# Start-up of the first feed-forward block: input load queue, order of norm operands and squares, and timing of the parameter and constant loads

A Trainium2 kernel in Tile, reviewed for correctness before it was run.

## The reference

~~~python
import jax, jax.numpy as jnp
from jax import lax
import numpy as np
D_MODEL = 1024
BATCH = 1
SEQ = 256
DEPTH = 2
D_MIX = D_MODEL
HEAD_DIM = 64
N_FOX_HEADS = 4
N_GMLP_GROUPS = 4
N_NSA_HEADS = 4
N_NSA_KV = 1
N_POOL_GROUPS = 4
W_FOX = N_FOX_HEADS * HEAD_DIM
W_GMLP = N_GMLP_GROUPS * HEAD_DIM
W_NSA = N_NSA_HEADS * HEAD_DIM
W_POOL = N_POOL_GROUPS * HEAD_DIM
W_NSA_KV = N_NSA_KV * HEAD_DIM
IN_SPLITS = (W_FOX, W_FOX, W_FOX, N_FOX_HEADS, W_GMLP, W_GMLP, W_NSA, W_NSA_KV, W_NSA_KV, W_NSA_KV, W_NSA_KV, W_NSA_KV, W_NSA_KV, 3 * N_NSA_HEADS, W_POOL)
N_IN = 3 * W_FOX + N_FOX_HEADS + 2 * W_GMLP + W_NSA + 6 * W_NSA_KV + 3 * N_NSA_HEADS + W_POOL
D_FF = 2816
ROPE_THETA = 500000.0
ROPE_DIM = HEAD_DIM // 4
Q_BLOCK = 128
NSA_Q_BLOCK = 64
GMLP_CHUNK = 128
CMP_LEN = 32
CMP_STRIDE = 16
CMP_HIDDEN = 256
SEL_LEN = 64
SEL_TOP = 16
WINDOW = 512
POOL_SIZES = (2, 4, 8, 16)
FFN_RES_WEIGHT = 0.5
EPS = 1e-6
NEG_INF = -1e30
SEL_FORCE = 1e3
kernel_name = 'hybrid_fox_gmlp_nsa_pool_macaron'
F32 = jnp.float32
def rms_norm(x, g):
    xf = x.astype(F32)
    y = xf * lax.rsqrt(jnp.mean(xf * xf, axis=-1, keepdims=True) + EPS)
    return (y * g.astype(F32)).astype(x.dtype)
def swiglu_ffn(x, g, w1, w3, w2):
    h = rms_norm(x, g)
    return (jax.nn.silu(h @ w1) * (h @ w3)) @ w2
def rope_partial(x, pos):
    half = ROPE_DIM // 2
    inv = ROPE_THETA ** (-jnp.arange(half, dtype=F32) * 2.0 / ROPE_DIM)
    ang = pos.astype(F32)[:, None] * inv[None, :]
    cos = jnp.cos(ang)[:, None, :].astype(x.dtype)
    sin = jnp.sin(ang)[:, None, :].astype(x.dtype)
    x1 = x[..., :half]
    x2 = x[..., half:ROPE_DIM]
    return jnp.concatenate([x1 * cos - x2 * sin, x2 * cos + x1 * sin, x[..., ROPE_DIM:]], axis=-1)
def split_mixing_columns(p):
    offs = []
    acc = 0
    for s in IN_SPLITS[:-1]:
        acc += s
        offs.append(acc)
    return jnp.split(p, offs, axis=-1)
def fox_mixer(q, k, v, f_logit, f_bias, g_q, g_k):
    B, T, H, Dh = q.shape
    q = rms_norm(q, g_q)
    k = rms_norm(k, g_k)
    log_f = jax.nn.log_sigmoid((f_logit + f_bias).astype(F32))
    c = jnp.cumsum(log_f, axis=1).transpose(0, 2, 1)
    scale = Dh ** -0.5
    kpos = jnp.arange(T)
    def block(i):
        t0 = i * Q_BLOCK
        q_i = lax.dynamic_slice_in_dim(q, t0, Q_BLOCK, axis=1)
        c_i = lax.dynamic_slice_in_dim(c, t0, Q_BLOCK, axis=2)
        s = jnp.einsum('bqhd,bshd->bhqs', q_i, k).astype(F32) * scale
        s = s + c_i[..., :, None] - c[:, :, None, :]
        qpos = t0 + jnp.arange(Q_BLOCK)
        s = jnp.where(kpos[None, :] <= qpos[:, None], s, NEG_INF)
        p = jax.nn.softmax(s, axis=-1).astype(v.dtype)
        return jnp.einsum('bhqs,bshd->bqhd', p, v)
    o = lax.map(block, jnp.arange(T // Q_BLOCK))
    return o.transpose(1, 0, 2, 3, 4).reshape(B, T, H * Dh)
def gmlp_mixer(u, v, g_v, w_s, b_s):
    B, T, W = u.shape
    G = N_GMLP_GROUPS
    Dg = W // G
    C = GMLP_CHUNK
    u = jax.nn.gelu(u)
    v = rms_norm(jax.nn.gelu(v).reshape(B, T, G, Dg), g_v.reshape(G, Dg))
    vc = v.reshape(B, T // C, C, G, Dg)
    w = w_s * jnp.tril(jnp.ones((C, C), w_s.dtype))
    s = jnp.einsum('gts,bcsgd->bctgd', w, vc) + b_s.T[:, :, None]
    return u * s.reshape(B, T, W)
def compress_kv(kv, pos_emb, w1, w2):
    B, T, Hk, Dh = kv.shape
    nc = (T - CMP_LEN) // CMP_STRIDE + 1
    idx = jnp.arange(nc)[:, None] * CMP_STRIDE + jnp.arange(CMP_LEN)[None, :]
    blocks = kv[:, idx] + pos_emb[None, None, :, None, :]
    flat = blocks.transpose(0, 1, 3, 2, 4).reshape(B, nc, Hk, CMP_LEN * Dh)
    return jax.nn.gelu(flat @ w1) @ w2
def cmp_to_sel_overlap(nc, nsel):
    cs = np.arange(nc) * CMP_STRIDE
    ce = cs + CMP_LEN
    ss = np.arange(nsel) * SEL_LEN
    se = ss + SEL_LEN
    ov = np.clip(np.minimum(ce[:, None], se[None, :]) - np.maximum(cs[:, None], ss[None, :]), 0, None)
    return jnp.asarray(ov / CMP_LEN, dtype=F32)
def nsa_mixer(q, kc, vc, ks, vs, kw, vw, gate_logit, gate_b, g_q, g_kc, g_ks, g_kw,
              pos_k, k_w1, k_w2, pos_v, v_w1, v_w2):
    B, T = q.shape[:2]
    H, Hk, Dh = N_NSA_HEADS, N_NSA_KV, HEAD_DIM
    Hg = H // Hk
    Qb = NSA_Q_BLOCK
    scale = Dh ** -0.5
    pos = jnp.arange(T)
    q = rope_partial(rms_norm(q.reshape(B, T, H, Dh), g_q), pos).reshape(B, T, Hk, Hg, Dh)
    kc, vc, ks, vs, kw, vw = [a.reshape(B, T, Hk, Dh) for a in (kc, vc, ks, vs, kw, vw)]
    nc = (T - CMP_LEN) // CMP_STRIDE + 1
    cmp_end = jnp.arange(nc) * CMP_STRIDE + CMP_LEN - 1
    k_cmp = rope_partial(rms_norm(compress_kv(kc, pos_k, k_w1, k_w2), g_kc), cmp_end)
    v_cmp = compress_kv(vc, pos_v, v_w1, v_w2)
    s = jnp.einsum('btghd,bngd->bghtn', q, k_cmp).astype(F32) * scale
    m_cmp = cmp_end[None, :] <= pos[:, None]
    p_cmp = jnp.where(m_cmp, jax.nn.softmax(jnp.where(m_cmp, s, NEG_INF), axis=-1), 0.0)
    o_cmp = jnp.einsum('bghtn,bngd->btghd', p_cmp.astype(v_cmp.dtype), v_cmp)
    nsel = T // SEL_LEN
    n_top = min(SEL_TOP, nsel)
    imp = jnp.einsum('bghtn,nj->bgtj', p_cmp, cmp_to_sel_overlap(nc, nsel))
    blk = jnp.arange(nsel)[None, :]
    cur = (pos // SEL_LEN)[:, None]
    forced = ((blk == 0) | (blk == cur) | (blk == cur - 1)).astype(F32)
    imp = jnp.where(blk <= cur, imp + SEL_FORCE * forced, NEG_INF)
    top_val, top_idx = lax.top_k(imp, n_top)
    top_ok = top_val > NEG_INF * 0.5
    ks = rope_partial(rms_norm(ks, g_ks), pos)
    ks_blocks = ks.reshape(B, nsel, SEL_LEN, Hk, Dh).transpose(0, 3, 1, 2, 4)
    vs_blocks = vs.reshape(B, nsel, SEL_LEN, Hk, Dh).transpose(0, 3, 1, 2, 4)
    kw_pad = jnp.pad(rope_partial(rms_norm(kw, g_kw), pos), ((0, 0), (WINDOW, 0), (0, 0), (0, 0)))
    vw_pad = jnp.pad(vw, ((0, 0), (WINDOW, 0), (0, 0), (0, 0)))
    bi = jnp.arange(B)[:, None, None, None]
    gi = jnp.arange(Hk)[None, :, None, None]
    m_len = n_top * SEL_LEN
    def block(i):
        t0 = i * Qb
        q_i = lax.dynamic_slice_in_dim(q, t0, Qb, axis=1)
        t_i = t0 + jnp.arange(Qb)
        idx = lax.dynamic_slice_in_dim(top_idx, t0, Qb, axis=2)
        ok = lax.dynamic_slice_in_dim(top_ok, t0, Qb, axis=2)
        k_g = ks_blocks[bi, gi, idx].reshape(B, Hk, Qb, m_len, Dh)
        v_g = vs_blocks[bi, gi, idx].reshape(B, Hk, Qb, m_len, Dh)
        kpos = (idx[..., None] * SEL_LEN + jnp.arange(SEL_LEN)).reshape(B, Hk, Qb, m_len)
        m_s = jnp.repeat(ok, SEL_LEN, axis=-1) & (kpos <= t_i[None, None, :, None])
        s = jnp.einsum('bqghd,bgqmd->bghqm', q_i, k_g).astype(F32) * scale
        p = jax.nn.softmax(jnp.where(m_s[:, :, None], s, NEG_INF), axis=-1)
        o_s = jnp.einsum('bghqm,bgqmd->bqghd', p.astype(v_g.dtype), v_g)
        kw_i = lax.dynamic_slice_in_dim(kw_pad, t0, WINDOW + Qb, axis=1)
        vw_i = lax.dynamic_slice_in_dim(vw_pad, t0, WINDOW + Qb, axis=1)
        wpos = t0 - WINDOW + jnp.arange(WINDOW + Qb)
        d = t_i[:, None] - wpos[None, :]
        m_w = (d >= 0) & (d < WINDOW) & (wpos[None, :] >= 0)
        s = jnp.einsum('bqghd,bsgd->bghqs', q_i, kw_i).astype(F32) * scale
        p = jax.nn.softmax(jnp.where(m_w, s, NEG_INF), axis=-1)
        o_w = jnp.einsum('bghqs,bsgd->bqghd', p.astype(vw_i.dtype), vw_i)
        return o_s, o_w
    o_s, o_w = lax.map(block, jnp.arange(T // Qb))
    o_s = o_s.transpose(1, 0, 2, 3, 4, 5).reshape(B, T, Hk, Hg, Dh)
    o_w = o_w.transpose(1, 0, 2, 3, 4, 5).reshape(B, T, Hk, Hg, Dh)
    g = jax.nn.sigmoid((gate_logit + gate_b).astype(F32)).astype(q.dtype).reshape(B, T, Hk, Hg, 3)
    o = g[..., 0:1] * o_cmp + g[..., 1:2] * o_s + g[..., 2:3] * o_w
    return o.reshape(B, T, H * Dh)
def pool_mixer(z, w_p, scale):
    B, T, W = z.shape
    G = N_POOL_GROUPS
    Dg = W // G
    zf = z.astype(F32)
    cs = jnp.cumsum(zf, axis=1)
    cs = jnp.concatenate([jnp.zeros_like(cs[:, :1]), cs], axis=1)
    win = jnp.repeat(jnp.array(POOL_SIZES, jnp.int32), Dg)
    t = jnp.arange(T)[:, None]
    lo = jnp.maximum(t + 1 - win[None, :], 0)
    lo_sum = jnp.take_along_axis(cs, jnp.broadcast_to(lo[None], (B, T, W)), axis=1)
    cnt = jnp.minimum(t + 1, win[None, :]).astype(F32)
    pooled = ((cs[:, 1:] - lo_sum) / cnt - zf).astype(z.dtype).reshape(B, T, G, Dg)
    y = jnp.einsum('btgd,gde->btge', pooled, w_p)
    return y.reshape(B, T, W) * scale
def setup_inputs(seed: int = 0) -> dict:
    key = jax.random.key(seed)
    ks = list(jax.random.split(key, 40))
    L = DEPTH
    def nrm(shape, scale):
        return jax.random.normal(ks.pop(), shape, F32) * scale
    def gain(shape):
        return 1.0 + 0.02 * jax.random.normal(ks.pop(), shape, F32)
    return {
        'x': nrm((BATCH, SEQ, D_MODEL), 1.0),
        'ffn1_norm': gain((L, D_MODEL)),
        'ffn1_w1': nrm((L, D_MODEL, D_FF), D_MODEL ** -0.5),
        'ffn1_w3': nrm((L, D_MODEL, D_FF), D_MODEL ** -0.5),
        'ffn1_w2': nrm((L, D_FF, D_MODEL), D_FF ** -0.5),
        'mix_norm': gain((L, D_MODEL)),
        'w_in': nrm((L, D_MODEL, N_IN), D_MODEL ** -0.5),
        'w_out': nrm((L, D_MIX, D_MODEL), D_MIX ** -0.5),
        'fox_f_bias': jax.random.uniform(ks.pop(), (L, N_FOX_HEADS), F32, 1.0, 4.0),
        'fox_q_norm': gain((L, HEAD_DIM)),
        'fox_k_norm': gain((L, HEAD_DIM)),
        'gmlp_v_norm': gain((L, W_GMLP)),
        'gmlp_w_s': nrm((L, N_GMLP_GROUPS, GMLP_CHUNK, GMLP_CHUNK), GMLP_CHUNK ** -0.5),
        'gmlp_b_s': gain((L, N_GMLP_GROUPS, GMLP_CHUNK)),
        'nsa_q_norm': gain((L, HEAD_DIM)),
        'nsa_kc_norm': gain((L, HEAD_DIM)),
        'nsa_ks_norm': gain((L, HEAD_DIM)),
        'nsa_kw_norm': gain((L, HEAD_DIM)),
        'nsa_cmp_pos_k': nrm((L, CMP_LEN, HEAD_DIM), 0.1),
        'nsa_cmp_k_w1': nrm((L, CMP_LEN * HEAD_DIM, CMP_HIDDEN), (CMP_LEN * HEAD_DIM) ** -0.5),
        'nsa_cmp_k_w2': nrm((L, CMP_HIDDEN, HEAD_DIM), CMP_HIDDEN ** -0.5),
        'nsa_cmp_pos_v': nrm((L, CMP_LEN, HEAD_DIM), 0.1),
        'nsa_cmp_v_w1': nrm((L, CMP_LEN * HEAD_DIM, CMP_HIDDEN), (CMP_LEN * HEAD_DIM) ** -0.5),
        'nsa_cmp_v_w2': nrm((L, CMP_HIDDEN, HEAD_DIM), CMP_HIDDEN ** -0.5),
        'nsa_gate_bias': nrm((L, 3 * N_NSA_HEADS), 0.02),
        'pool_w': nrm((L, N_POOL_GROUPS, W_POOL // N_POOL_GROUPS, W_POOL // N_POOL_GROUPS), (W_POOL // N_POOL_GROUPS) ** -0.5),
        'pool_scale': gain((L, W_POOL)),
        'ffn2_norm': gain((L, D_MODEL)),
        'ffn2_w1': nrm((L, D_MODEL, D_FF), D_MODEL ** -0.5),
        'ffn2_w3': nrm((L, D_MODEL, D_FF), D_MODEL ** -0.5),
        'ffn2_w2': nrm((L, D_FF, D_MODEL), D_FF ** -0.5),
    }
def reference(x, ffn1_norm, ffn1_w1, ffn1_w3, ffn1_w2, mix_norm, w_in, w_out,
              fox_f_bias, fox_q_norm, fox_k_norm, gmlp_v_norm, gmlp_w_s, gmlp_b_s,
              nsa_q_norm, nsa_kc_norm, nsa_ks_norm, nsa_kw_norm,
              nsa_cmp_pos_k, nsa_cmp_k_w1, nsa_cmp_k_w2, nsa_cmp_pos_v, nsa_cmp_v_w1, nsa_cmp_v_w2,
              nsa_gate_bias, pool_w, pool_scale, ffn2_norm, ffn2_w1, ffn2_w3, ffn2_w2):
    B, T, _ = x.shape
    for l in range(DEPTH):
        x = x + FFN_RES_WEIGHT * swiglu_ffn(x, ffn1_norm[l], ffn1_w1[l], ffn1_w3[l], ffn1_w2[l])
        h = rms_norm(x, mix_norm[l])
        (fq, fk, fv, ff, gu, gv, nq, nkc, nvc, nks, nvs, nkw, nvw, ng, pz) = split_mixing_columns(h @ w_in[l])
        fshape = (B, T, N_FOX_HEADS, HEAD_DIM)
        o_a = fox_mixer(fq.reshape(fshape), fk.reshape(fshape), fv.reshape(fshape), ff,
                        fox_f_bias[l], fox_q_norm[l], fox_k_norm[l])
        o_b = gmlp_mixer(gu, gv, gmlp_v_norm[l], gmlp_w_s[l], gmlp_b_s[l])
        o_c = nsa_mixer(nq, nkc, nvc, nks, nvs, nkw, nvw, ng, nsa_gate_bias[l],
                        nsa_q_norm[l], nsa_kc_norm[l], nsa_ks_norm[l], nsa_kw_norm[l],
                        nsa_cmp_pos_k[l], nsa_cmp_k_w1[l], nsa_cmp_k_w2[l],
                        nsa_cmp_pos_v[l], nsa_cmp_v_w1[l], nsa_cmp_v_w2[l])
        o_d = pool_mixer(pz, pool_w[l], pool_scale[l])
        x = x + jnp.concatenate([o_a, o_b, o_c, o_d], axis=-1) @ w_out[l]
        x = x + FFN_RES_WEIGHT * swiglu_ffn(x, ffn2_norm[l], ffn2_w1[l], ffn2_w3[l], ffn2_w2[l])
    return x
_first_inputs = setup_inputs
def setup_inputs(seed=0):
    import zlib
    import numpy as np
    out = dict(_first_inputs(seed))
    spreads = {}
    factors = {'ffn1_norm': 4.836,
     'mix_norm': 3.369,
     'fox_q_norm': 8.0,
     'fox_k_norm': 8.0,
     'gmlp_v_norm': 8.0,
     'gmlp_b_s': 7.553,
     'nsa_q_norm': 8.0,
     'nsa_kc_norm': 8.0,
     'nsa_ks_norm': 8.0,
     'nsa_kw_norm': 8.0,
     'nsa_cmp_pos_k': 8.0,
     'nsa_cmp_pos_v': 3.397,
     'nsa_gate_bias': 8.0,
     'pool_scale': 5.659,
     'ffn2_norm': 6.221}
    for name, (base, spread) in spreads.items():
        noise = np.random.default_rng([zlib.crc32(name.encode()), seed]).standard_normal(out[name].shape)
        drawn = base * np.exp(spread * noise) if base else spread * noise
        out[name] = __import__('jax').numpy.asarray(drawn.astype(out[name].dtype))
    for name, factor in factors.items():
        out[name] = (out[name] * factor).astype(out[name].dtype)
    return out
_narrow_inputs = setup_inputs
def setup_inputs(seed=0):
    out = dict(_narrow_inputs(seed))
    wider = {'gmlp_v_norm': 4.0,
     'gmlp_b_s': 3.02,
     'nsa_kc_norm': 12.0,
     'nsa_ks_norm': 3.89,
     'nsa_kw_norm': 4.22,
     'nsa_cmp_pos_v': 7.01,
     'nsa_gate_bias': 12.0,
     'pool_scale': 3.02}
    for name, times in wider.items():
        mean = out[name].mean()
        out[name] = (mean + times * (out[name] - mean)).astype(out[name].dtype)
    return out
_drawn_inputs = setup_inputs
def setup_inputs(seed=0):
    import zlib
    import numpy as np
    out = dict(_drawn_inputs(seed))
    spreads = {}
    factors = {}
    for name, (base, spread) in spreads.items():
        noise = np.random.default_rng([zlib.crc32(name.encode()), seed]).standard_normal(out[name].shape)
        drawn = base * np.exp(spread * noise) if base else spread * noise
        out[name] = __import__('jax').numpy.asarray(drawn.astype(out[name].dtype))
    for name, factor in factors.items():
        out[name] = (out[name] * factor).astype(out[name].dtype)
    return out
~~~

## The kernel before

This version passed the check below.

Parts that the change does not touch are left out, as marked.

~~~python
from types import SimpleNamespace
import numpy as np
import concourse.bass as bass
import concourse.tile as tile
from concourse import mybir
from concourse._compat import with_exitstack
F32 = mybir.dt.float32
F32R = mybir.dt.float32r
AF = mybir.ActivationFunctionType
ALU = mybir.AluOpType
AX = mybir.AxisListType
PSUM = bass.MemoryType.PSUM
L = 2
T = 256
D = 1024
DFF = 2816
NM = DFF // 128
EPS = 1e-6
NEG = -1e30
NC = 15
NTILES = 35
_COLS = {}
_o = 0
for _n, _w in (("fq", 256), ("fk", 256), ("fv", 256), ("ff", 4), ("gu", 256), ("gv", 256), ("nq", 256),
               ("kc", 64), ("vc", 64), ("ks", 64), ("vs", 64), ("kw", 64), ("vw", 64), ("ng", 12), ("pz", 256)):
    _COLS[_n] = (_o, _w)
    _o += _w
NIN = _o
_GROUPS = {"A": ("kc", "vc", "gv"), "B": ("nq", "ks", "kw"), "D": ("fv", "vs", "vw", "ff", "ng"), "C": ("fq", "fk")}
_GW = {g: sum(_COLS[n][1] for n in ns) for g, ns in _GROUPS.items()}
_KORD = (2, 3, 6, 7, 4, 5, 0, 1)
def _offsets(items):
    at, o = {}, 0
    for n, w in items:
        at[n] = (o, w)
        o += w
    return at, o
_PAR, _NPAR = _offsets((("mix_g", 8), ("ffn2_g", 8), ("fgq", 1), ("fgk", 1), ("ngain", 384),
                        ("gvn", 256), ("bs", 256), ("bias16", 16), ("pos", 32), ("pscale", 2), ("kcn", 64),
                        ("cw2", 256), ("wsT", 512), ("pw", 256)))
_CON, _NCON = _offsets((("mask", 256),
                        ("rope", 64), ("crope", 32), ("cmask", 32), ("crow", 2), ("eighth", 14),
                        ("band", 1088), ("stack", 16)))
@with_exitstack
def tile_macaron(ctx, tc, xT, g0, const0, consts, params, w13, w2, wA, wB, wD, wC, wE, wcmp, wo, out):
    nc = tc.nc
    def pool(name, bufs, **kw):
        return ctx.enter_context(tc.tile_pool(name=name, bufs=bufs, **kw))
    const = pool("const", 1)
    raws = pool("raw", 3)
    spl = pool("spl", 4)
    wk = pool("wk", 2)
    at = pool("at", 6)
    w1p = pool("w1p", 1)
    tiles = pool("tiles", NTILES)
    banks = pool("banks", 8, space=PSUM)
    def bank_a():
        a = banks.tile([128, 512], F32, name="a", tag="bank")
        return a
    def bank_h():
        h = banks.tile([128, 512], F32, name="h", tag="bank")
        return h
    def s2():
        s = tiles.tile([128, 512], F32, name="s", tag="tile")
        return s
    def halves(s):
        return s.rearrange("p (a n) -> p a n", a=2)
    def split(src, n, cuts=4, loads=1):
        h = spl.tile([128, 2048], F32R)
        lo = spl.tile([128, 2048], F32R)
        r = raws.tile([128, 2048], F32)
        def part(a, b):
            nc.sync.dma_start(r[:, a:b], src[:, a:b])
            for i in range(a, b, n // cuts):
                c = slice(i, min(i + n // cuts, b))
                nc.scalar.activation(h[:, c], r[:, c], AF.Copy)
                nc.vector.tensor_tensor(lo[:, c], r[:, c], h[:, c].bitcast(F32), op=ALU.subtract)
        for i in range(loads):
            part(n * i // loads, n * (i + 1) // loads)
        return (h[:, :n], lo[:, :n]) if loads else (h[:, :n], lo[:, :n], part)
    def split_scaled(src, scale, n=T):
        hl = tiles.tile([128, 2 * n], F32R, name="hl", tag="tile")
        th, tl = hl[:, :n], hl[:, n:]
        if scale is None:
            nc.scalar.activation(th, src, AF.Copy)
            nc.vector.tensor_tensor(tl, src, th.bitcast(F32), op=ALU.subtract)
        else:
            nc.scalar.activation(th, src, AF.Copy, scale=scale)
            nc.vector.scalar_tensor_tensor(tl, src, scale, th.bitcast(F32), op0=ALU.mult, op1=ALU.subtract)
        return th, tl, hl
    def mm3(o, wgt, mov, start, stop):
        nc.tensor.matmul(o, wgt[0], mov[0], start=start, stop=False)
        nc.tensor.matmul(o, wgt[0], mov[1], start=False, stop=False)
        return nc.tensor.matmul(o, wgt[1], mov[0], start=False, stop=stop)
    def mm2(o, wgt, mov, start, stop):
        nc.tensor.matmul(o, wgt[0], mov[2], start=start, stop=False)
        return nc.tensor.matmul(o[:, :T], wgt[1], mov[0], start=False, stop=stop)
    nc.scalar.preload_act_table_set("silu_and_others")
    idle = s2()[:, 0:256]
    nc.vector.memset(idle, 0.0)
    hot = bank_h()
    for _ in range(5):
        nc.tensor.matmul(hot[:, :256], idle[:, :128], idle, start=True, stop=True)
    g0t = const.tile([128, 8 * L], F32)
    x = const.tile([128, 8, T], F32)
    c0t = const.tile([128, 384], F32)
    cst = const.tile([128, _NCON], F32)
    ident, tri1 = c0t[:, 0:128], c0t[:, 128:384]
    tri, ones = tri1[:, 0:128], tri1[:, 128:256]
    def C(name, p=128):
        o, w = _CON[name]
        return cst[0:p, o:o + w]
    mhalf = const.tile([128, 16], F32)
    nc.vector.memset(mhalf, -0.5)
    mask = C("mask")
    nkz = const.tile([128, 2, 2, 256], F32)
    fkz = const.tile([128, 2, 2, 256], F32)
    kcz = const.tile([128, 2, 16], F32)
    vbd = const.tile([128, 2, 128], F32)
    pcm = const.tile([128, 8, 32], F32)
    for tl0 in (nkz, fkz, kcz, vbd, pcm):
        nc.gpsimd.memset(tl0, 0.0)
    rope = C("rope").rearrange("p (a t c) -> p a t c", a=2, t=2)
    def inv_rms(ss, n, width, p=128):
        ms = wk.tile([128, 16], F32)
        nc.gpsimd.tensor_scalar(ms[:p, :width], ss, 1.0 / n, EPS, op0=ALU.mult, op1=ALU.add)
        iv = wk.tile([128, 16], F32)
        nc.gpsimd.tensor_tensor(iv[:p, :width], ms[:p, :width], mhalf[:p, :width], op=ALU.pow)
        return iv[:p, :width]
    class Norm:
        def __init__(self, gain, on_pool=False):
            self.gain, self.xs, self.sq, self.on_pool = gain, [], [], on_pool
        def chunk(self, k):
            self.xs.append(split_scaled(x[:, k, :], self.gain[:, k:k + 1]))
            if k % 2:
                j = s2()
                xk = x[:, k - 1:k + 1, :].rearrange("p a n -> p (a n)")
                if self.on_pool:
                    nc.gpsimd.tensor_tensor(j, xk, xk, op=ALU.mult)
                else:
                    nc.scalar.activation(j, xk, AF.Square)
                self.sq.append(j)
            if k % 4 == 3:
                b, a = self.sq.pop(), self.sq.pop()
                nc.gpsimd.tensor_tensor(a, a, b, op=ALU.add)
                self.sq.append(a)
        def rstd(self):
            a, b = self.sq
            nc.gpsimd.tensor_tensor(a, a, b, op=ALU.add)
            nc.gpsimd.tensor_tensor(a[:, 0:T], a[:, 0:T], a[:, T:2 * T], op=ALU.add)
            p = bank_h()
            for t in range(2):
                nc.tensor.matmul(p[:, t:t + 1], a[:, 128 * t:128 * t + 128], ones[:, 0:1], start=True, stop=True)
            ms = wk.tile([128, 2], F32)
            nc.vector.tensor_scalar(ms, p[:, 0:2], 1.0 / D, EPS, op0=ALU.mult, op1=ALU.add)
            rs = wk.tile([128, 2], F32)
            nc.gpsimd.tensor_tensor(rs, ms, mhalf[:, 0:2], op=ALU.pow)
            return rs
    def finish(k, accs, factor, norm):
        for acc in accs:
            nc.vector.scalar_tensor_tensor(x[:, k, :], acc, factor, x[:, k, :], op0=ALU.mult, op1=ALU.add)
        if norm is not None:
            norm.chunk(k)
        else:
            nc.sync.dma_start(out[:, k, :], x[:, k, :])
    def bcast_rows(rstd):
        p = bank_h()
        for t in range(2):
            nc.tensor.transpose(p[:, 128 * t:128 * t + 128], rstd[:, t:t + 1].to_broadcast([128, 128]), ident)
        rb = wk.tile([128, T], F32)
        nc.vector.tensor_copy(rb, p[:, :T])
        return rb
    def ffn(l, f, norm, gain, at_step):
        first = norm is None
        if first:
            norm = Norm(g0t, True)
        w13s, hid, w2s, st = {}, {}, {}, {}
        def up_products(m, k):
            h, lo = w13s[m]
            for j in range(2):
                c = slice(256 * k + 128 * j, 256 * k + 128 * j + 128)
                ins = mm2(st[m][j], (h[:, c], lo[:, c]), norm.xs[k], k == 0, k == 7)
            return ins
        def up_first():
            parts = []
            for m in range(2):
                st[m] = [bank_h(), bank_h()]
                h, lo, part = split(w13[l, f, m], 2048, loads=0)
                w13s[m] = h, lo
                parts.append(part)
            for a, b in ((0, 1), (1, 2), (2, 4), (4, 6), (6, 8)):
                nc.sync.dma_start(x[:, a:b, :], xT[:, a:b, :])
                if a == 0:
                    nc.sync.dma_start(g0t, g0)
                for k in range(a, b):
                    norm.chunk(k)
                for part in parts:
                    part(256 * a, 256 * b)
                for k in range(a, b):
                    for m in range(2):
                        up_products(m, k)
            for fn in at_step.get(1, ()):
                fn()
        def up(m, mid=None):
            w13s[m] = split(w13[l, f, m], 2048, cuts=4 if m < 3 else 2, loads=2 if first and m == 2 else 1)
            for fn in at_step.get(m, ()):
                fn()
            st[m] = [bank_h(), bank_h()]
            for k in range(8):
                ins = up_products(m, k)
                if k == (1 if first else 3) and mid is not None:
                    with tc.issue_after(ins.ins):
                        mid()
        def act(m):
            hr = halves(s2())
            for j in range(2):
                nc.scalar.activation(hr[:, j, :], st[m][j][:, T:], AF.Copy)
                nc.vector.tensor_tensor(hr[:, j, :], st[m][j][:, :T], hr[:, j, :], op=ALU.add)
            nc.vector.tensor_tensor(hr, hr, st["rb"].unsqueeze(1).to_broadcast([128, 2, T]), op=ALU.mult)
            gt = hr[:, 0, :]
            nc.scalar.activation(gt, gt, AF.Silu)
            nc.vector.tensor_tensor(gt, gt, hr[:, 1, :], op=ALU.mult)
            hid[m] = split_scaled(gt, None)
        def w2_slot(i):
            w2s[i] = split(w2[l, f, i], 2048, cuts=2)
        def down(c):
            acc = bank_a()
            for m in range(NM):
                i, o = divmod(NM * c + m, 16)
                if i not in w2s:
                    w2_slot(i)
                s = slice(128 * o, 128 * o + 128)
                mm2(acc, (w2s[i][0][:, s], w2s[i][1][:, s]), hid[m], m == 0, m == NM - 1)
            return halves(acc)
        def rows():
            st["rb"] = bcast_rows(st["rstd"])
            act(0)
            act(1)
        for m in range(NM):
            if not (first and m < 2):
                up(m, rows if m == 2 else None)
            elif m == 0:
                up_first()
            if m == 1:
                st["rstd"] = norm.rstd()
            if m > 1:
                act(m)
        nxt = None if gain is None else Norm(gain)
        for c in range(8):
            acc = down(c)
            finish(c, (acc[:, 0, :], acc[:, 1, :]), 0.5, nxt)
        return nxt
    def mixer(l, norm, par):
        def Pm(name, p=128):
            o, w = _PAR[name]
            return par[0:p, o:o + w]
        xs = norm.xs
        oT = {}
        e = SimpleNamespace()
        def scales():
            e.rstd = norm.rstd()
            rs8 = wk.tile([128, 2, 14], F32)
            for t in range(2):
                nc.gpsimd.tensor_scalar(rs8[:, t, :], C("eighth"), e.rstd[:, t:t + 1], None, op0=ALU.mult)
            e.rs8 = rs8
        def project(wg, n):
            ps = [bank_a(), bank_a()]
            for q in range(2):
                h, lo = split(wg[q], 4 * n)
                for kk in range(4):
                    k = 4 * q + kk
                    s = slice(n * kk, n * kk + n)
                    for t in range(2):
                        tok = slice(128 * t, 128 * t + 128)
                        mm3(ps[t][:, :n], (xs[k][0][:, tok], xs[k][1][:, tok]), (h[:, s], lo[:, s]), k == 0, k == 7)
            return ps
        def head_scales(ps, nh, width, col):
            hs = wk.tile([128, 2, 8], F32)
            for t in range(2):
                sq = s2()
                nc.scalar.activation(sq[:, :width], ps[t][:, :width], AF.Square, scale=e.rstd[:, t:t + 1])
                nc.vector.tensor_reduce(hs[:, t, :nh], sq[:, :width].rearrange("p (h d) -> p h d", d=64),
                                        op=ALU.add, axis=AX.X)
            hi = wk.tile([128, 2, 8], F32)
            nc.gpsimd.tensor_scalar(hi[:, :, :nh], hs[:, :, :nh], 1.0 / 64, EPS, op0=ALU.mult, op1=ALU.add)
            hr = wk.tile([128, 2, 8], F32, name="hrt")
            nc.gpsimd.tensor_tensor(hr[:, :, :nh], hi[:, :, :nh],
                                    mhalf.rearrange("p (a b) -> p a b", a=2)[:, :, :nh], op=ALU.pow)
            ht = wk.tile([128, 2, 8], F32)
            nc.gpsimd.tensor_tensor(ht[:, :, :nh], hr[:, :, :nh], e.rs8[:, :, col:col + nh], op=ALU.mult)
            return ht
        def head_norm(ps, ht, nh, width):
            nt = [s2(), s2()]
            for t in range(2):
                nc.vector.tensor_tensor(nt[t][:, :width].rearrange("p (h d) -> p h d", d=64),
                                        ps[t][:, :width].rearrange("p (h d) -> p h d", d=64),
                                        ht[:, t, :nh].unsqueeze(2).to_broadcast([128, nh, 64]), op=ALU.mult)
            return nt
        def transposed(blocks):
            p = bank_h()
            for i, b in enumerate(blocks):
                nc.tensor.transpose(p[:, 128 * i:128 * i + 128], b, ident)
            return halves(p)
        def a_proj():
            e.pA = project(wA[l], 384)
        def a_evac():
            kcv = halves(s2())
            gv = halves(s2())
            for t in range(2):
                nc.scalar.activation(kcv[:, t, 0:128], e.pA[t][:, 0:128], AF.Copy, scale=e.rstd[:, t:t + 1])
                nc.vector.tensor_scalar(kcv[:, t, 128:192], e.pA[t][:, 0:64], e.rstd[:, t:t + 1], None, op0=ALU.mult)
                nc.scalar.activation(gv[:, t, :], e.pA[t][:, 128:384], AF.Gelu_apprx_tanh, scale=e.rstd[:, t:t + 1])
            e.kcv, e.gv = kcv, gv
        def cmp_windows():
# ... lines 315 to 317 left out
            bhl = [tiles.tile([128, 512], F32R, name="bhl", tag="tile")[:, 0:32 * NC].rearrange("p (s n) -> p s n", s=16)
# ... lines 319 to 331 left out
        def cmp_hidden(a):
            p = bank_h()
            for q in range(2):
                h, lo = split(wcmp[l, a, q], 2048)
                for s in range(8):
                    cs = slice(256 * s, 256 * s + 256)
                    nc.tensor.matmul(p[0:2 * NC, 0:256], e.bhl[a][:, 8 * q + s, :], h[:, cs],
                                     start=q == 0 and s == 0, stop=False)
                    nc.tensor.matmul(p[0:NC, 0:256], e.bhl[a][:, 8 * q + s, 0:NC], lo[:, cs],
                                     start=False, stop=q == 1 and s == 7)
            hid = wk.tile([32, 256], F32)
            nc.vector.tensor_copy(hid[0:2 * NC, :], p[0:2 * NC, 0:256])
            return hid
        def cmp_gelu(a, hid):
            p = bank_h().rearrange("p (h n) -> p h n", h=2)
            for hb in range(2):
                nc.tensor.matmul(p[:, hb, 0:NC], hid[0:2 * NC, 128 * hb:128 * hb + 128], C("stack", 2 * NC)[:, 0:NC],
                                 start=True, stop=True)
            if a == 0:
                ch = w1p.tile([128, 2, 16], F32)
                nc.scalar.activation(ch[:, :, 0:NC], p[:, :, 0:NC], AF.Gelu_apprx_tanh)
                e.ch = ch
            else:
                chv = w1p.tile([128, 2, 4, 32], F32)
                nc.gpsimd.memset(chv, 0.0)
                for hb in range(2):
                    e.gelu = nc.scalar.activation(chv[:, hb, :, 0:NC], p[:, hb, 0:NC].unsqueeze(1).to_broadcast([128, 4, NC]),
                                         AF.Gelu_apprx_tanh)
                e.chv = chv
        def cmp_out():
# ... lines 362 to 372 left out
            kss = wk.tile([128, 1], F32)
            kcn = w1p.tile([16, 128], F32)
            nc.scalar.activation(kcn[0:NC, 64:128], pkc[0:NC, 0:64], AF.Square, accum_out=kss[0:NC, :])
            kiv = inv_rms(kss[0:NC, :], 64, 1, NC)
            nc.vector.scalar_tensor_tensor(kcn[0:NC, 0:64], pkc[0:NC, 0:64], kiv, Pm("kcn", NC), op0=ALU.mult,
                                           op1=ALU.mult)
            cr = C("crope", NC).rearrange("p (a c) -> p a c", a=2)
            ct = w1p.tile([16, 32], F32)
# ... lines 381 to 392 left out
        def u_proj():
            h, lo = split(wE[l, 0], 2048)
            pu = halves(bank_h())
            for c in range(2):
                for k in range(8):
                    s = slice(256 * k + 128 * c, 256 * k + 128 * c + 128)
                    mm3(pu[:, c, :], (h[:, s], lo[:, s]), xs[k], k == 0, k == 7)
            e.pu = pu
        def u_evac():
# ... lines 402 to 406 left out
        def gate_norm():
            gsq = halves(s2())
            nc.scalar.activation(gsq, e.gv, AF.Square)
            gss = wk.tile([128, 8], F32)
            nc.vector.tensor_reduce(gss, gsq.rearrange("p t (g d) -> p (t g) d", d=64), op=ALU.add, axis=AX.X)
# ... lines 412 to 421 left out
        def gate_mix():
            pg = halves(bank_h())
            for g in range(4):
                rows = slice(64 * (g % 2), 64 * (g % 2) + 64)
                for t in range(2):
                    nc.tensor.matmul(pg[rows, g // 2, 128 * t:128 * t + 128], e.gvn[:, t, 64 * g:64 * g + 64],
                                     e.wsT[:, g, :], start=True, stop=True)
            go = halves(s2())
            bs = Pm("bs").rearrange("p (c n) -> p c n", c=2)
# ... lines 431 to 437 left out
        def z_proj():
            h, lo = split(wE[l, 1], 2048)
            pz = halves(bank_h())
            for t in range(2):
                tok = slice(128 * t, 128 * t + 128)
                for k in range(8):
                    s = slice(256 * k, 256 * k + 256)
                    mm3(pz[:, t, :], (xs[k][0][:, tok], xs[k][1][:, tok]), (h[:, s], lo[:, s]), k == 0, k == 7)
            z = halves(s2())
            for t in range(2):
                nc.scalar.activation(z[:, t, :], pz[:, t, :], AF.Copy, scale=e.rstd[:, t:t + 1])
            e.z = z
        def pool_mix():
            band = C("band").rearrange("p (g n) -> p g n", g=4)
            pp = halves(bank_h())
            for g in range(4):
                o = pp[64 * (g % 2):64 * (g % 2) + 64, g // 2, :]
                zg = slice(64 * g, 64 * g + 64)
                nc.tensor.matmul(o[:, 0:128], e.z[:, 0, zg], band[:, g, 0:128], start=True, stop=False)
                nc.tensor.matmul(o[:, 128:256], e.z[:, 1, zg], band[:, g, 128:256], start=False, stop=False)
                nc.tensor.matmul(o[:, 128:144], e.z[:, 0, zg], band[:, g, 256:272], start=False, stop=True)
            po = halves(s2())
            nc.scalar.activation(po, pp, AF.Copy)
            e.po = po
        def pool_out():
            pw = Pm("pw").rearrange("p (c e) -> p c e", c=2)
            py = halves(bank_h())
            for c in range(2):
                nc.tensor.matmul(py[:, c, :], pw[:, c, :], e.po[:, c, :], start=True, stop=True)
            for c in range(2):
                oT[6 + c] = split_scaled(py[:, c, :], Pm("pscale")[:, c:c + 1])
# ... lines 469 to 472 left out
        def b_post():
            nt = head_norm(e.pB, e.hB, 6, 384)
            nqk = w1p.tile([128, 2, 448], F32)
# ... lines 476 to 478 left out
            ra = w1p.tile([128, 2, 6, 16], F32)
            rc = w1p.tile([128, 2, 6, 16], F32)
# ... lines 481 to 488 left out
        def keys(dst, p, scale):
            for par2 in range(2):
                rows = slice(64 * par2, 64 * par2 + 64)
                nc.scalar.activation(dst[rows, :, par2, :], p[rows], AF.Copy,
                                     scale=1.0 if scale is None else scale[rows])
        def b_heads():
            nqT = halves(s2())
# ... lines 496 to 502 left out
        def d_post():
            v = [s2(), s2()]
            gl = w1p.tile([128, 2, 16], F32)
# ... lines 506 to 510 left out
        def gates():
            gate = w1p.tile([128, 2, 12], F32)
# ... lines 513 to 519 left out
            lf = w1p.tile([128, 2, 4], F32)
# ... lines 521 to 525 left out
        def forget_sums():
            pc = bank_h()
            nc.tensor.matmul(pc[:, 0:4], tri, e.lf[:, 0, :], start=True, stop=True)
            nc.tensor.matmul(pc[:, 4:8], ones, e.lf[:, 0, :], start=True, stop=False)
            nc.tensor.matmul(pc[:, 4:8], tri, e.lf[:, 1, :], start=False, stop=True)
            cc = wk.tile([128, 2, 4], F32)
            nc.vector.tensor_copy(cc.rearrange("p t h -> p (t h)"), pc[:, 0:8])
            ncc = wk.tile([128, 2, 4], F32)
# ... lines 534 to 558 left out
        def cmp_scores():
            p = bank_h()
            for t in range(2):
                for pair in range(2):
                    o = 32 * (2 * t + pair)
                    nc.tensor.matmul(p[:, o:o + 32].rearrange("p (a n) -> p a n", a=2)[:, :, 0:NC],
                                     e.nqT[:, pair, 128 * t:128 * t + 128], kcz[:, :, 0:NC], start=True, stop=True)
            sc = w1p.tile([128, 2, 4, 16], F32)
            nc.vector.tensor_tensor(sc[:, :, :, 0:NC],
# ... lines 568 to 571 left out
            cmx = wk.tile([128, 8], F32)
# ... lines 573 to 575 left out
            csm = wk.tile([128, 8], F32)
            nc.vector.tensor_reduce(csm, sc8, op=ALU.add, axis=AX.X)
            crv = wk.tile([128, 2, 4], F32)
# ... lines 579 to 584 left out
        def cmp_weights():
# ... lines 586 to 589 left out
            pcT = w1p.tile([128, 256], F32)
            nc.scalar.activation(pcT, p[:, 0:256], AF.Copy)
            e.pcT = pcT
        def scores(jb):
            s = bank_h()
            nc.tensor.matmul(s[:, 0:128], jb.q()[:, 0:128], jb.k[:, 0:128], start=True, stop=True)
            nc.tensor.matmul(s[:, 128:384], jb.q()[:, 128:256], jb.k[:, 0:256], start=True, stop=True)
            bias = jb.bias()
            sn = s2()
            nm = at.tile([128, 2], F32)
            sm = at.tile([128, 2], F32)
# ... lines 601 to 606 left out
        def weights(jb):
            rv = at.tile([128, 2], F32)
# ... lines 609 to 619 left out
        def values(jb):
# ... lines 621 to 623 left out
            nc.tensor.matmul(e.acc[rows, 0:256], e.v[0][:, jb.v:jb.v + 64], jb.pT[:, 0:256], start=jb.branch != 2,
                             stop=False)
            nc.tensor.matmul(e.acc[rows, 128:256], e.v[1][:, jb.v:jb.v + 64], jb.pT[:, 256:384], start=False,
                             stop=jb.branch is None)
            if jb.done is not None and jb.branch is not None:
                nc.tensor.matmul(e.acc[:, 0:256], vbd[:, jb.hh // 2, :], e.pcT, start=False, stop=True)
            if jb.done is not None:
                oT[jb.done] = split_scaled(e.acc[:, 0:256], None)
        jobs = []
        for hh in range(4):
            for br in (1, 2):
                jobs.append(SimpleNamespace(
                    hh=hh, branch=br, q=lambda hh=hh: e.nqT[:, hh // 2, :], k=nkz[:, (br - 1) ^ (hh % 2), hh % 2, :],
                    bias=lambda: (mask[:, 128:256], mask), v=192 + 64 * br, first=hh % 2 == 0 and br == 1, pair=hh // 2,
                    done=4 + hh // 2 if hh % 2 and br == 2 else None))
        for hh in range(4):
            jobs.append(SimpleNamespace(
                hh=hh, branch=None, q=lambda hh=hh: e.fqT[:, hh // 2, :], k=fkz[:, hh // 2, hh % 2, :],
                bias=lambda hh=hh: fox_bias(hh), v=64 * hh, first=hh % 2 == 0, pair=hh // 2, done=hh // 2 if hh % 2 else None))
        def attention(i):
            if i < len(jobs):
                scores(jobs[i])
            if 0 <= i - 2 < len(jobs):
                weights(jobs[i - 2])
            if 0 <= i - 4 < len(jobs):
                values(jobs[i - 4])
        def out_part(d, q, accs):
            h, lo = split(wo[l, d, q], 2048)
            for c in range(4):
                for kk in range(4):
                    s = slice(512 * kk + 128 * c, 512 * kk + 128 * c + 128)
                    mm3(accs[c // 2][:, c % 2, :], (h[:, s], lo[:, s]), oT[_KORD[4 * q + kk]],
                        q == 0 and kk == 0 and c % 2 == 0, q == 1 and kk == 3 and c % 2 == 1)
                    yield
        def fill(n):
            for _ in range(n):
                next(filler, None)
        a_proj()
        scales()
        a_evac()
        e.accs = [bank_a(), bank_a()]
        z_proj()
        cmp_windows()
        u_proj()
        gate_norm()
        b_proj()
        b_stats()
        u_evac()
        hk = cmp_hidden(0)
        hv = cmp_hidden(1)
        gate_mix()
        pool_mix()
        cmp_gelu(0, hk)
        cmp_gelu(1, hv)
        b_post()
        cmp_out()
        pool_out()
        cmp_keys()
        b_heads()
        d_proj()
        attention(0)
        d_post()
        attention(1)
        c_proj()
        c_stats()
        gates()
        wacc = [halves(bank_a()), halves(bank_a())]
        filler = out_part(0, 0, wacc)
        forget_sums()
        attention(2)
        attention(3)
        cmp_scores()
        attention(4)
        fill(2)
        c_post()
        cmp_weights()
        fill(2)
        attention(5)
        fill(1)
        c_heads()
        fill(2)
        attention(6)
        fill(2)
        attention(7)
        fill(1)
        attention(8)
        attention(9)
        fill(1)
        attention(10)
        fill(3)
        attention(11)
        fill(2)
        attention(12)
        attention(13)
        attention(14)
        attention(15)
        nxt = Norm(Pm("ffn2_g"))
        fill(16)
        for _ in out_part(0, 1, wacc):
            pass
        for c in range(0, 4, 2):
            for i in range(2):
                finish(c + i, (wacc[c // 2][:, i, :],), 1.0, nxt)
        wacc = [halves(bank_a()), halves(bank_a())]
        for q in range(2):
            for _ in out_part(1, q, wacc):
                pass
        for c in range(0, 4, 2):
            for i in range(2):
                finish(4 + c + i, (wacc[c // 2][:, i, :],), 1.0, nxt)
        return nxt
    norm = None
    for l in range(L):
        par = const.tile([128, _NPAR], F32, name="par")
        steps = {2: [lambda: nc.sync.dma_start(par, params[l])]}
        if l == 0:
            steps[1] = [lambda: nc.sync.dma_start(c0t, const0)]
            steps[3] = [lambda: nc.sync.dma_start(cst, consts)]
        o, w = _PAR["mix_g"]
        norm = ffn(l, 0, norm, par[:, o:o + w], steps)
        norm = mixer(l, norm, par)
        norm = ffn(l, 1, norm, None if l == L - 1 else g0t[:, 8 * l + 8:8 * l + 16], {})
def _constants():
    f = np.float32
    s, t = np.arange(128)[:, None], np.arange(128)[None, :]
    c = {}
    c["mask"] = np.concatenate([np.zeros((128, 128)), np.where(t <= s, 0.0, NEG)], 1)
    first = np.concatenate([np.eye(128), s <= t, np.ones((128, 128))], 1).astype(f)
    inv = f(500000.0) ** (-np.arange(8, dtype=f) * f(2.0) / f(16))
    def tables(pos):
        ang = (pos.astype(f)[:, None] * inv[None, :]).astype(np.float64)
        return np.concatenate([np.cos(ang)] * 2, 1), np.concatenate([-np.sin(ang), np.sin(ang)], 1)
    co, si = tables(np.arange(T))
    c["rope"] = np.stack([co.reshape(2, 128, 16), si.reshape(2, 128, 16)]).transpose(2, 0, 1, 3).reshape(128, 64)
    end = np.arange(NC) * 16 + 31
    co, si = tables(end)
    c["crope"] = np.zeros((128, 32))
    c["crope"][:NC] = np.concatenate([co, si], 1)
    tok = (np.arange(2)[None, :] * 128 + np.arange(128)[:, None])
    cm = np.where(end[None, None, :] <= tok[:, :, None], 0.0, NEG)
    c["cmask"] = np.concatenate([cm, np.zeros((128, 2, 1))], 2).reshape(128, 32)
    c["crow"] = (tok >= 31).astype(f)
    c["eighth"] = np.tile(np.array([0.125] * 4 + [1.0] * 4 + [0.125] * 4 + [1.0] * 2), (128, 1))
    band = np.zeros((128, 4, 272))
    for g, win in enumerate((2, 4, 8, 16)):
        ss, tt = np.arange(T)[:, None], np.arange(T)[None, :]
        m = ((ss <= tt) & (ss > tt - win)) / np.minimum(tt + 1, win) - (ss == tt)
        band[:, g, 0:128] = m[0:128, 0:128]
        band[:, g, 128:256] = m[128:256, 128:256]
        band[:, g, 256:272] = m[0:128, 128:144]
    c["band"] = band.reshape(128, 1088)
    c["stack"] = np.zeros((128, 16))
    c["stack"][0:NC, 0:NC] = c["stack"][NC:2 * NC, 0:NC] = np.eye(NC)
    return first, np.concatenate([np.asarray(c[n], dtype=f).reshape(128, w) for n, (_, w) in _CON.items()], 1)
def _pack(a):
    f = np.float32
    a = {k: np.asarray(v) for k, v in a.items()}
    col = lambda g: g.reshape(L, -1, 128).transpose(0, 2, 1)
    rep = lambda g: np.broadcast_to(g[:, None, :], (L, 128, g.shape[-1]))
    p = {}
    p["mix_g"], p["ffn2_g"] = col(a["mix_norm"]), col(a["ffn2_norm"])
    p["fgq"] = np.tile(a["fox_q_norm"], (1, 2))[:, :, None]
    p["fgk"] = np.tile(a["fox_k_norm"], (1, 2))[:, :, None]
    p["ngain"] = rep(np.concatenate([np.tile(a["nsa_q_norm"], (1, 4)), a["nsa_ks_norm"], a["nsa_kw_norm"]], 1))
    p["gvn"] = rep(a["gmlp_v_norm"])
    p["bs"] = np.repeat(a["gmlp_b_s"].reshape(L, 2, 2, 128), 64, axis=2).transpose(0, 2, 1, 3)
    p["bias16"] = rep(np.concatenate([a["fox_f_bias"], a["nsa_gate_bias"]], 1))
    pos = np.stack([a["nsa_cmp_pos_k"], a["nsa_cmp_pos_v"]], 1)
    p["pos"] = pos.reshape(L, 2, 16, 2, 64).transpose(0, 3, 4, 1, 2)
    p["pscale"] = col(a["pool_scale"])
    p["kcn"] = rep(a["nsa_kc_norm"])
    cw2 = np.stack([a["nsa_cmp_k_w2"], a["nsa_cmp_v_w2"]], 1)
    p["cw2"] = cw2.reshape(L, 2, 2, 128, 64).transpose(0, 3, 1, 2, 4)
    p["wsT"] = a["gmlp_w_s"].transpose(0, 3, 1, 2)
    pw = np.zeros((L, 2, 64, 2, 2, 64), f)
    for e in range(2):
        pw[:, e, :, :, e, :] = a["pool_w"][:, e::2].transpose(0, 2, 1, 3)
    p["pw"] = pw
    params = np.concatenate([np.asarray(p[n], dtype=f).reshape(L, 128, w) for n, (_, w) in _PAR.items()], 2)
    rows = lambda w: w.reshape(L, 8, 128, -1).transpose(0, 2, 1, 3)
    w13, w2 = [], []
    for i in (1, 2):
        up = np.stack([a[f"ffn{i}_w1"], a[f"ffn{i}_w3"]], 1).reshape(L, 2, 8, 128, NM, 128)
        w13.append(up.transpose(0, 4, 3, 2, 1, 5).reshape(L, NM, 128, 2048))
        down = a[f"ffn{i}_w2"].reshape(L, NM, 128, 8, 128).transpose(0, 2, 3, 1, 4)
        w2.append(down.reshape(L, 128, NM // 2, 2048).transpose(0, 2, 1, 3))
    win = {n: a["w_in"][:, :, o:o + w] for n, (o, w) in _COLS.items()}
    def group(names):
        w = rows(np.concatenate([win[n] for n in names], 2))
        return w.reshape(L, 128, 2, -1).transpose(0, 2, 1, 3)
    cw1 = np.stack([a["nsa_cmp_k_w1"], a["nsa_cmp_v_w1"]], 1).reshape(L, 2, 2, 8, 128, 256)
    wo = a["w_out"].reshape(L, 8, 128, 2, 512)[:, list(_KORD)].reshape(L, 2, 4, 128, 2, 512)
    x = a["x"][0]
    const0, consts = _constants()
    return {
        "xT": x.T.reshape(8, 128, T).transpose(1, 0, 2),
        "g0": a["ffn1_norm"].reshape(L, 8, 128).transpose(2, 0, 1).reshape(128, 16),
        "const0": const0,
        "consts": consts,
        "params": params,
        "w13": np.stack(w13, 1), "w2": np.stack(w2, 1),
        "wA": group(_GROUPS["A"]), "wB": group(_GROUPS["B"]), "wD": group(_GROUPS["D"]), "wC": group(_GROUPS["C"]),
        "wE": np.stack([rows(win["gu"]).reshape(L, 128, 2048), rows(win["pz"]).reshape(L, 128, 2048)], 1),
        "wcmp": cw1.transpose(0, 1, 2, 4, 3, 5).reshape(L, 2, 2, 128, 2048),
        "wo": wo.transpose(0, 4, 1, 3, 2, 5).reshape(L, 2, 2, 128, 2048),
    }
def kernel(**inputs):
    import concourse.bacc as bacc
    from concourse.bass_utils import run_bass_kernel_spmd
    nc = bacc.Bacc("TRN2", target_bir_lowering=False, num_devices=1)
    arrays, args = {}, []
    for name, a in _pack(inputs).items():
        a = np.ascontiguousarray(a)
        arrays[f"in_{name}_dram"] = a
        args.append(nc.dram_tensor(f"in_{name}_dram", a.shape, mybir.dt.from_np(a.dtype), kind="ExternalInput").ap())
    args.append(nc.dram_tensor("out_0_dram", (128, 8, T), F32, kind="ExternalOutput").ap())
    with tile.TileContext(nc) as tc:
        tile_macaron(tc, *args)
    r = run_bass_kernel_spmd(nc, [arrays], core_ids=[0])
    return np.ascontiguousarray(r.results[0]["out_0_dram"].transpose(2, 1, 0).reshape(1, T, D))
~~~

## The change

The change shortens the time before the first real matmul. The first slice of `x` and the gains `g0t` are fetched from the ScalarE queue at the very start, so the sync queue can begin with weights. In `up_first` the norm's scaled operands stay in the critical loop, while the sums of squares move behind all the products and run on ScalarE as in every other norm. The large `par` and `cst` loads move to later up-projection steps, where they no longer compete with the first weight tiles.

~~~diff
--- before.py
+++ after.py
@@ -94,16 +94,18 @@
         return nc.tensor.matmul(o, wgt[1], mov[0], start=False, stop=stop)
     def mm2(o, wgt, mov, start, stop):
         nc.tensor.matmul(o, wgt[0], mov[2], start=start, stop=False)
         return nc.tensor.matmul(o[:, :T], wgt[1], mov[0], start=False, stop=stop)
+    g0t = const.tile([128, 8 * L], F32)
+    x = const.tile([128, 8, T], F32)
+    nc.scalar.dma_start(x[:, 0:1, :], xT[:, 0:1, :])
+    nc.scalar.dma_start(g0t, g0)
     nc.scalar.preload_act_table_set("silu_and_others")
     idle = s2()[:, 0:256]
     nc.vector.memset(idle, 0.0)
     hot = bank_h()
     for _ in range(5):
         nc.tensor.matmul(hot[:, :256], idle[:, :128], idle, start=True, stop=True)
-    g0t = const.tile([128, 8 * L], F32)
-    x = const.tile([128, 8, T], F32)
     c0t = const.tile([128, 384], F32)
     cst = const.tile([128, _NCON], F32)
     ident, tri1 = c0t[:, 0:128], c0t[:, 128:384]
     tri, ones = tri1[:, 0:128], tri1[:, 128:256]
@@ -127,19 +129,19 @@
         iv = wk.tile([128, 16], F32)
         nc.gpsimd.tensor_tensor(iv[:p, :width], ms[:p, :width], mhalf[:p, :width], op=ALU.pow)
         return iv[:p, :width]
     class Norm:
-        def __init__(self, gain, on_pool=False):
-            self.gain, self.xs, self.sq, self.on_pool = gain, [], [], on_pool
+        def __init__(self, gain):
+            self.gain, self.xs, self.sq = gain, [], []
         def chunk(self, k):
+            self.operand(k)
+            self.square(k)
+        def operand(self, k):
             self.xs.append(split_scaled(x[:, k, :], self.gain[:, k:k + 1]))
+        def square(self, k):
             if k % 2:
                 j = s2()
-                xk = x[:, k - 1:k + 1, :].rearrange("p a n -> p (a n)")
-                if self.on_pool:
-                    nc.gpsimd.tensor_tensor(j, xk, xk, op=ALU.mult)
-                else:
-                    nc.scalar.activation(j, xk, AF.Square)
+                nc.scalar.activation(j, x[:, k - 1:k + 1, :].rearrange("p a n -> p (a n)"), AF.Square)
                 self.sq.append(j)
             if k % 4 == 3:
                 b, a = self.sq.pop(), self.sq.pop()
                 nc.gpsimd.tensor_tensor(a, a, b, op=ALU.add)
@@ -172,9 +174,9 @@
         return rb
     def ffn(l, f, norm, gain, at_step):
         first = norm is None
         if first:
-            norm = Norm(g0t, True)
+            norm = Norm(g0t)
         w13s, hid, w2s, st = {}, {}, {}, {}
         def up_products(m, k):
             h, lo = w13s[m]
             for j in range(2):
@@ -188,20 +190,21 @@
                 h, lo, part = split(w13[l, f, m], 2048, loads=0)
                 w13s[m] = h, lo
                 parts.append(part)
             for a, b in ((0, 1), (1, 2), (2, 4), (4, 6), (6, 8)):
-                nc.sync.dma_start(x[:, a:b, :], xT[:, a:b, :])
-                if a == 0:
-                    nc.sync.dma_start(g0t, g0)
-                for k in range(a, b):
-                    norm.chunk(k)
+                if a:
+                    nc.sync.dma_start(x[:, a:b, :], xT[:, a:b, :])
                 for part in parts:
                     part(256 * a, 256 * b)
+                for k in range(a, b):
+                    norm.operand(k)
                 for k in range(a, b):
                     for m in range(2):
                         up_products(m, k)
             for fn in at_step.get(1, ()):
                 fn()
+            for k in range(8):
+                norm.square(k)
         def up(m, mid=None):
             w13s[m] = split(w13[l, f, m], 2048, cuts=4 if m < 3 else 2, loads=2 if first and m == 2 else 1)
             for fn in at_step.get(m, ()):
                 fn()
@@ -734,12 +737,12 @@
         return nxt
     norm = None
     for l in range(L):
         par = const.tile([128, _NPAR], F32, name="par")
-        steps = {2: [lambda: nc.sync.dma_start(par, params[l])]}
+        steps = {6: [lambda: nc.sync.dma_start(par, params[l])]}
         if l == 0:
             steps[1] = [lambda: nc.sync.dma_start(c0t, const0)]
-            steps[3] = [lambda: nc.sync.dma_start(cst, consts)]
+            steps[10] = [lambda: nc.sync.dma_start(cst, consts)]
         o, w = _PAR["mix_g"]
         norm = ffn(l, 0, norm, par[:, o:o + w], steps)
         norm = mixer(l, norm, par)
         norm = ffn(l, 1, norm, None if l == L - 1 else g0t[:, 8 * l + 8:8 * l + 16], {})
~~~

## The check

The check is the build for the chip, then a run in the instruction-level simulator with its race detector on. The run must end, and the outputs must be finite and agree with the reference within bounds. The ways it can end:

A. it passes
B. a data race: two accesses to the same memory (SBUF, PSUM or DRAM) that nothing orders, a PSUM bank conflict among them
C. a semaphore race: a wait that different increments can meet, or an increment or clear that is not ordered with a wait and can change what the wait sees
D. deadlock or hang: instructions wait on each other for ever, whether the build finds the cycle, the simulator stops, or the run times out
E. NaN or inf turns up in an output or on the way
F. wrong values: finite, but they differ from the reference by more than the check allows
G. a read of memory that was never written or still holds another tile's data, or an access out of bounds
H. the build refuses the kernel: no space, an operand or instruction that the hardware rules do not allow, or a check of the builder such as low-precision accumulation
I. the chip stops the program with an error

## The review, before the run

**`x` and `g0t` loads.** `nc.scalar.dma_start(x[:, 0:1, :], xT[:, 0:1, :])` writes slice 0, and the loop guarded by `if a:` writes slices 1:2, 2:4, 4:6 and 6:8. Together they cover 0..7 once, with no overlap and no gap. Both tiles are created before the DMAs, and the old creations lower down are removed, so no second `x` shadows the loaded one. `split_scaled(x[:, k, :], self.gain[:, k:k + 1])` reads both tiles, and both dependencies go through tracked tiles. Plain copies may be issued from ScalarE (the Trainium skill, "DMA: Bandwidth & Descriptors"). The two DMAs wait on nothing, so they cannot hold up the ScalarE queue.

**ScalarE order in `up_first`.** `part(...)` now precedes `norm.operand(k)`. If ScalarE keeps this order, it waits for weight pieces before it makes the operand. Those pieces come from sync DMAs into `r` tiles 0 and 1 of 3, which need nothing from ScalarE. No cycle arises.

**Deferred squares.** `norm.square(k)` for k = 0..7 runs after the loop, when all of `x` is loaded.
- k=1 pushes one tile. k=3 pushes another and folds the two into one. k=5 and k=7 do the same.
- At k=7 the two pops take the newest two entries, so `self.sq` ends with two entries, as `a, b = self.sq` in `rstd` needs.
- `rstd()` is called at `m == 1`, after `up_first` returns.
- `finish` still calls `chunk`, which does operand then square, so later norms are unchanged. No shown caller passes `on_pool` any more.

**Slots of tag "tile" (35).** First writes run idle, eight operands, four squares, then `hr` and `hid` pairs. The start holds at most 13. The up loop peaks near 8 operands + 22 `hid` + one or two `hr`, about 32. The squares are freed by the `rstd` matmuls, long before the later `hid` tiles. During the down loop the old operands are gone, leaving 22 + 8 + a few squares. The change adds no tile.

**PSUM banks (8).** First writes run `hot`, four for `st[0]` and `st[1]`, one for `rstd`, two for `st[2]`: eight. The ninth, in `bcast_rows`, takes the bank of `hot`, whose only users are the five warm-up matmuls. `st[3]` takes banks freed by then: those of `rstd` and `bcast_rows`, or those of `st[0]` after `act(0)`, which `rows` issues inside `up(2)`. This is the same sequence as before.

**`c0t`.** `rstd` reads `ones` and `bcast_rows` reads `ident`. The load at step 1 still runs inside `up_first`, ahead of both.

**`par` at step 6.** Within `ffn(l, 0)` its only use is `Norm(gain)` in the down loop, after all 22 up steps. The mixer comes later still. For layer 1 the single slot is reused; its last layer 0 readers are in `mixer(0)`, which ends before `ffn(0,1)`. The lambda is called in the same trip of the loop, so `l` and `par` are right.

**`cst` at step 10.** `C("mask")` and `rope` near the top only form views. The first real reads are in the mixer, such as `C("eighth")` in `scales`. Step 10 exists because `NM` is 22, and `up` looks up every m from 2.

**Numerics.** The first norm's squares move from GpSimd to `AF.Square` on ScalarE. All other norms in the passing version already do this, and Square is among the functions with a 1 ULP budget (the Trainium skill, "ScalarE: Activation LUTs"). The scaled operands are computed as before. With T=256 there are four selection blocks and `n_top` is 4, so no close ranking can flip.

**Least trust.** The two ScalarE-queue DMAs ahead of `preload_act_table_set` are the only new mechanism: the shown code issued every load from sync before. Completion waits for both queues are generated by the framework, the regions are disjoint, and the table load does not touch the loaded data. No line here breaks that ordering.

A 93%, B 1%, C 1%, D 2%, E 0.5%, F 1%, G 0.5%, H 0.9%, I 0.1%

Forecast: A

## The result

The version passed the check. It also gave the right result on a Trainium2 chip.

## An earlier try

An earlier version of this change read memory that it had not written, or went out of bounds:

~~~text
RuntimeError: Attempt to read data for sbuf tensor c0t_92 (id: 9) accessed memory that's uninitialized
~~~

From that version to this one:

~~~diff
--- before.py
+++ after.py
@@ -194,18 +194,20 @@
                 if a:
                     nc.sync.dma_start(x[:, a:b, :], xT[:, a:b, :])
                 for part in parts:
                     part(256 * a, 256 * b)
                 for k in range(a, b):
                     norm.operand(k)
                 for k in range(a, b):
                     for m in range(2):
                         up_products(m, k)
+            for fn in at_step.get(1, ()):
+                fn()
             for k in range(8):
                 norm.square(k)
         def up(m, mid=None):
             w13s[m] = split(w13[l, f, m], 2048, cuts=4 if m < 3 else 2, loads=2 if first and m == 2 else 1)
             for fn in at_step.get(m, ()):
                 fn()
             st[m] = [bank_h(), bank_h()]
             for k in range(8):
                 ins = up_products(m, k)
@@ -732,19 +734,19 @@
         for c in range(0, 4, 2):
             for i in range(2):
                 finish(4 + c + i, (wacc[c // 2][:, i, :],), 1.0, nxt)
         return nxt
     norm = None
     for l in range(L):
         par = const.tile([128, _NPAR], F32, name="par")
         steps = {6: [lambda: nc.sync.dma_start(par, params[l])]}
         if l == 0:
-            steps[2] = [lambda: nc.sync.dma_start(c0t, const0)]
+            steps[1] = [lambda: nc.sync.dma_start(c0t, const0)]
             steps[10] = [lambda: nc.sync.dma_start(cst, consts)]
         o, w = _PAR["mix_g"]
         norm = ffn(l, 0, norm, par[:, o:o + w], steps)
         norm = mixer(l, norm, par)
         norm = ffn(l, 1, norm, None if l == L - 1 else g0t[:, 8 * l + 8:8 * l + 16], {})
 def _constants():
     f = np.float32
     s, t = np.arange(128)[:, None], np.arange(128)[None, :]
     c = {}
~~~

## Which parts matter

Each of these was run through the same check:

- the change without its part at lines 192 to 199 (from `nc.sync.dma_start(x[:, a:b, :], xT[:, a:b, :])`) of the kernel before: was refused by the build ("ValueError: too many values to unpack (expected 2) /   line 845, in kernel: tile_macaron(tc, *args) /   line 747, in tile_macaron: norm = ffn(l, 0, norm, par[:, o:o + w], steps)")
- the change without its part at lines 204 to 741 (from `def up(m, mid=None):`) of the kernel before: was refused by the build ("ValueError: not enough values to unpack (expected 2, got 0) /   line 842, in kernel: tile_macaron(tc, *args) /   line 744, in tile_macaron: norm = ffn(l, 0, norm, par[:, o:o + w], steps)")

## Why

The runs tie the outcome to two things: the constants in `c0t` are requested before their first reader in the code, and the list of squares holds exactly two tiles when `rstd` unpacks it. The other runs bear on both.

**`c0t` and the first `rstd`.** In the first block the loop over `m` takes `up_first()` at m = 0. It skips `up` at m = 1 and calls `norm.rstd()` there. It reaches `up(2)` only at m = 2. `rstd` multiplies by `ones[:, 0:1]`, a view of `c0t`.

The earlier try registered the load as `steps[2]`, so the DMA stood in `up(2)`, after that read in code order. The dependency tracking follows the order of the code, so a reader placed first gets no wait on a later writer. The simulator refused the read: "sbuf tensor c0t_92 (id: 9) accessed memory that's uninitialized". The message names the tensor and not the reader. The matmul in `rstd` is the only reader of `c0t` ahead of step 2, because the transposes with `ident` run in `rows`, inside `up(2)` and after its step list.

The version that passed needs two lines together: `steps[1] = [lambda: nc.sync.dma_start(c0t, const0)]`, and the loop `for fn in at_step.get(1, ()):` in `up_first`. `up(1)` never runs in the first block, so with `steps[1]` alone the load would never be issued (not run).

**Exactly eight squares.** `square` pushes at k = 1, 3, 5, 7 and folds two into one at k = 3 and 7. Eight calls leave two entries, which `a, b = self.sq` takes.
- With the loop part left out, the old `norm.chunk(k)` stays in the loop and the trailing loop squares again. The count goes 2, 3, 4→3, 4, 5→4. The build stopped with "too many values to unpack (expected 2)".
- With the last part left out, operands are made but nothing is squared. The build stopped with "not enough values to unpack (expected 2, got 0)". That run also restored the old steps for `par` and `cst`. It died before they mattered, so it says nothing about them.

**`x` and `g0t`.** Slice 0 comes from the ScalarE queue and slices 1 to 7 from the sync queue under `if a:`, so each slice is loaded once. Both tiles are created before their loads and `split_scaled` reads them later in the code. Dropping the early DMA while keeping `if a:` would leave slice 0 unwritten (not run).

**Slots.** `hid` tiles need `st["rb"]`, which needs `rstd`, which consumes the squares. The deferred squares are therefore never live together with `hid` tiles. Up to `rstd` the first writes take at most 1 + 8 + 4 = 13 of 35.

**`par` and `cst`.** `par` at step 6 is first read in the down loop, after all 22 up steps. `cst` at step 10 is first read in the mixer. A key of 22 or more would never be looked up, because `NM` is 22 (not run).

**Not settled.** No run isolates the ScalarE-queue loads, the two later loads, or the move of the squares from GpSimd to `AF.Square`. They are supported by the code and by the pass of the whole. No timing is shown, so whether the start became shorter is open.

## On a chip

A simulator pass leaves open how loads from two issuing queues interleave in real time. The Trainium skill, "DMA: Bandwidth & Descriptors", says they share the same 16 engines and that only the full completion count means that all of a load's data has landed. The run on a Trainium2 chip gave the right result, which covers this version as run; nothing shown gives its speed.

## The review in hindsight

The forecast was right. Two steps decided it. The first was the count of `self.sq` over k = 0..7, ending in two entries. Both runs with a part left out fail on that count.

The second was the line on `c0t`: "The load at step 1 still runs inside `up_first`, ahead of both." The earlier try failed with that load one step later.

What could be sharper is the ranking. The review gave least trust to the ScalarE-queue DMAs and called them "the only new mechanism", while the place that had broken in the earlier try, a load that this diff leaves where it was, got two sentences. It noted under `cst` that `up` looks up every m from 2, but did not draw from this that the loop over `at_step.get(1, ())` in `up_first` is the only thing that issues the `c0t` load. The condition `if not (first and m < 2):` shows this. In a change that shifts loads between step numbers, the load with the nearest reader has the thinnest margin.

## What to carry to other kernels

When a change moves loads to later steps, find the first reader of each loaded tile in code order and check that the load's statement precedes it. Dependency tracking does not make a reader wait for a writer that comes after it in the code. Check also that the step a load is registered under is really visited, special cases of the loop included. When a helper is split in two, count the calls of each half: in the runs above, squaring twice and not squaring at all both broke the unpacking that followed.
